# Reordering of the last channel tile in the recurrent stage: gate matmuls, branch Gelu and the first gate-projection product

A Trainium2 kernel in raw Bass, reviewed for correctness before it was run.

## The reference

~~~python
import jax, jax.numpy as jnp
from jax import lax
import numpy as np
D_MODEL = 1024
BATCH = 1
SEQ = 1024
DEPTH = 1
DEC_BATCH = 1
DEC_SEQ = 64
PAST_LEN = 2048
CHUNK = 64
D_RNN = 1024
N_RNN_HEADS = 16
RNN_BLOCK = D_RNN // N_RNN_HEADS
CONV_W = 4
LRU_C = 8.0
N_HEADS = 16
HEAD_DIM = 64
D_ATTN = N_HEADS * HEAD_DIM
Q_BLOCK = 128
N_GROUPS = 4
EXPERTS_PER_GROUP = 8
N_EXPERTS = N_GROUPS * EXPERTS_PER_GROUP
TOP_K = 2
D_EXPERT = 512
MOE_BLOCK = 128
EPS = 1e-6
NEG_INF = -1e30
D_IN = 2 * D_RNN + 3 * D_ATTN + N_HEADS + 2 * D_MODEL
SPLIT_POINTS = (D_RNN, 2 * D_RNN, 2 * D_RNN + D_ATTN, 2 * D_RNN + 2 * D_ATTN, 2 * D_RNN + 3 * D_ATTN,
                2 * D_RNN + 3 * D_ATTN + N_HEADS, 2 * D_RNN + 3 * D_ATTN + N_HEADS + D_MODEL)
kernel_name = "hawk_fox_hier_moe_stream_step"
def _rmsnorm(x, g):
    xf = x.astype(jnp.float32)
    y = xf * lax.rsqrt(jnp.mean(xf * xf, axis=-1, keepdims=True) + EPS)
    return (y * g.astype(jnp.float32)).astype(x.dtype)
def _lru_combine(left, right):
    a1, b1 = left
    a2, b2 = right
    return a1 * a2, a2 * b1 + b2
def _rg_lru(u, h0, w_a, b_a, w_x, b_x, lru_lambda):
    B, T, _ = u.shape
    ub = u.reshape(B, T, N_RNN_HEADS, RNN_BLOCK)
    r = jax.nn.sigmoid((jnp.einsum('bthi,hij->bthj', ub, w_a).reshape(B, T, D_RNN) + b_a).astype(jnp.float32))
    i = jax.nn.sigmoid((jnp.einsum('bthi,hij->bthj', ub, w_x).reshape(B, T, D_RNN) + b_x).astype(jnp.float32))
    log_a = -LRU_C * r * jax.nn.softplus(-lru_lambda.astype(jnp.float32))
    a = jnp.exp(log_a)
    b = jnp.sqrt(-jnp.expm1(2.0 * log_a)) * (i * u.astype(jnp.float32))
    b = b.at[:, 0].add(a[:, 0] * h0.astype(jnp.float32))
    _, h = lax.associative_scan(_lru_combine, (a, b), axis=1)
    return h, h[:, -1]
def _fox_attention(q, k, v, c_q, c_k, past):
    B, T, H, DH = q.shape
    qb = min(Q_BLOCK, T)
    nb = T // qb
    k_pos = jnp.arange(k.shape[1])
    ckT = c_k.transpose(0, 2, 1)[:, :, None, :]
    scale = HEAD_DIM ** -0.5
    def block(args):
        q_blk, cq_blk, q_pos = args
        s = jnp.einsum('bqhd,bkhd->bhqk', q_blk, k).astype(jnp.float32) * scale
        s = s + cq_blk.astype(jnp.float32).transpose(0, 2, 1)[..., None] - ckT
        s = jnp.where(k_pos[None, :] <= q_pos[:, None], s, NEG_INF)
        p = jax.nn.softmax(s, axis=-1)
        return jnp.einsum('bhqk,bkhd->bqhd', p.astype(v.dtype), v)
    q_r = q.reshape(B, nb, qb, H, DH).transpose(1, 0, 2, 3, 4)
    cq_r = c_q.reshape(B, nb, qb, H).transpose(1, 0, 2, 3)
    pos_r = (past + jnp.arange(T)).reshape(nb, qb)
    out = lax.map(block, (q_r, cq_r, pos_r))
    return out.transpose(1, 0, 2, 3, 4).reshape(B, T, H, DH)
def _grouped_experts(xf, eid, gate, w_gate_e, w_up_e, w_down_e):
    N, D = xf.shape
    A = N * TOP_K
    flat_e = eid.reshape(-1)
    order = jnp.argsort(flat_e)
    se = flat_e[order]
    tok = (order // TOP_K).astype(jnp.int32)
    counts = jnp.bincount(flat_e, length=N_EXPERTS)
    padded = (counts + MOE_BLOCK - 1) // MOE_BLOCK * MOE_BLOCK
    start = jnp.cumsum(counts) - counts
    pend = jnp.cumsum(padded)
    pstart = pend - padded
    dest = pstart[se] + jnp.arange(A) - start[se]
    nblk = (A + MOE_BLOCK - 1) // MOE_BLOCK + N_EXPERTS
    R = nblk * MOE_BLOCK
    row_tok = jnp.full((R,), N, jnp.int32).at[dest].set(tok)
    row_gate = jnp.zeros((R,), xf.dtype).at[dest].set(gate.reshape(-1)[order].astype(xf.dtype))
    blk_e = jnp.minimum(jnp.searchsorted(pend, jnp.arange(nblk) * MOE_BLOCK, side='right'), N_EXPERTS - 1)
    xpad = jnp.concatenate([xf, jnp.zeros((1, D), xf.dtype)], axis=0)
    xb = xpad[row_tok].reshape(nblk, MOE_BLOCK, D)
    def expert_block(args):
        xblk, e = args
        hdn = jax.nn.silu(xblk @ w_gate_e[e]) * (xblk @ w_up_e[e])
        return hdn @ w_down_e[e]
    yb = lax.map(expert_block, (xb, blk_e)).reshape(R, D)
    y = jnp.zeros((N + 1, D), xf.dtype).at[row_tok].add(yb * row_gate[:, None])
    return y[:N]
def _hier_moe(h, w_route_group, b_route_group, w_route_expert, b_route_expert, w_gate_e, w_up_e, w_down_e):
    B, T, D = h.shape
    xf = h.reshape(-1, D)
    N = xf.shape[0]
    g_logits = (xf @ w_route_group).astype(jnp.float32) + b_route_group.astype(jnp.float32)
    g_prob = jax.nn.softmax(g_logits, axis=-1)
    grp = jnp.argmax(g_logits, axis=-1)
    g_w = jnp.take_along_axis(g_prob, grp[:, None], axis=1)
    e_logits = ((xf @ w_route_expert).astype(jnp.float32) + b_route_expert.astype(jnp.float32)).reshape(N, N_GROUPS, EXPERTS_PER_GROUP)
    e_in = jnp.take_along_axis(e_logits, grp[:, None, None], axis=1)[:, 0]
    top_v, top_i = lax.top_k(e_in, TOP_K)
    gate = jax.nn.softmax(top_v, axis=-1) * g_w
    eid = grp[:, None] * EXPERTS_PER_GROUP + top_i
    return _grouped_experts(xf, eid, gate, w_gate_e, w_up_e, w_down_e).reshape(B, T, D)
def _layer(x, conv_hist, h0, k_hist, v_hist, lf_hist,
           norm1_g, w_in, conv_w, conv_b, w_a, b_a, w_x, b_x, lru_lambda, b_f, q_norm_g, k_norm_g,
           w_rnn_out, w_attn_out, w_o, norm2_g, w_route_group, b_route_group, w_route_expert, b_route_expert,
           w_gate_e, w_up_e, w_down_e):
    B, T, _ = x.shape
    P = k_hist.shape[1]
    xn = _rmsnorm(x, norm1_g)
    z = xn @ w_in
    u_x, u_g, q, k, v, f_logit, g_rnn, g_attn = jnp.split(z, SPLIT_POINTS, axis=-1)
    conv_in = jnp.concatenate([conv_hist.astype(u_x.dtype), u_x], axis=1)
    conv_out = lax.conv_general_dilated(conv_in, conv_w.astype(u_x.dtype)[:, None, :], (1,), 'VALID',
                                        dimension_numbers=('NWC', 'WIO', 'NWC'),
                                        feature_group_count=D_RNN) + conv_b
    new_conv = conv_in[:, -(CONV_W - 1):]
    h_seq, h_last = _rg_lru(conv_out, h0, w_a, b_a, w_x, b_x, lru_lambda)
    rnn_y = (jax.nn.gelu(u_g) * h_seq.astype(x.dtype)) @ w_rnn_out
    q = _rmsnorm(q.reshape(B, T, N_HEADS, HEAD_DIM), q_norm_g)
    k = _rmsnorm(k.reshape(B, T, N_HEADS, HEAD_DIM), k_norm_g)
    v = v.reshape(B, T, N_HEADS, HEAD_DIM)
    lf = jax.nn.log_sigmoid(f_logit.astype(jnp.float32) + b_f.astype(jnp.float32))
    k_all = jnp.concatenate([k_hist.astype(k.dtype), k], axis=1)
    v_all = jnp.concatenate([v_hist.astype(v.dtype), v], axis=1)
    c_all = jnp.cumsum(jnp.concatenate([lf_hist.astype(jnp.float32), lf], axis=1), axis=1)
    attn = _fox_attention(q, k_all, v_all, c_all[:, P:], c_all, P)
    attn_y = attn.reshape(B, T, D_ATTN) @ w_attn_out
    x = x + (jax.nn.sigmoid(g_rnn) * rnn_y + jax.nn.sigmoid(g_attn) * attn_y) @ w_o
    x = x + _hier_moe(_rmsnorm(x, norm2_g), w_route_group, b_route_group, w_route_expert, b_route_expert,
                      w_gate_e, w_up_e, w_down_e)
    return x, new_conv, h_last, k, v, lf
def setup_inputs(seed: int = 0) -> dict:
    key = jax.random.key(seed)
    ks = jax.random.split(key, 32)
    n = jax.random.normal
    L = DEPTH
    u = jax.random.uniform(ks[14], (L, D_RNN), minval=0.9, maxval=0.999)
    a0 = u ** (1.0 / LRU_C)
    return {
        "x_prompt": n(ks[0], (BATCH, SEQ, D_MODEL), jnp.float32),
        "x_sample": n(ks[1], (DEC_BATCH, DEC_SEQ, D_MODEL), jnp.float32),
        "cache_k": n(ks[2], (L, DEC_BATCH, PAST_LEN, N_HEADS, HEAD_DIM), jnp.float32),
        "cache_v": n(ks[3], (L, DEC_BATCH, PAST_LEN, N_HEADS, HEAD_DIM), jnp.float32),
        "cache_logf": jax.nn.log_sigmoid(3.0 + n(ks[4], (L, DEC_BATCH, PAST_LEN, N_HEADS), jnp.float32)),
        "state_conv": n(ks[5], (L, DEC_BATCH, CONV_W - 1, D_RNN), jnp.float32),
        "state_rglru": 0.5 * n(ks[6], (L, DEC_BATCH, D_RNN), jnp.float32),
        "norm1_g": 1.0 + 0.05 * n(ks[7], (L, D_MODEL), jnp.float32),
        "w_in": n(ks[8], (L, D_MODEL, D_IN), jnp.float32) * D_MODEL ** -0.5,
        "conv_w": n(ks[9], (L, CONV_W, D_RNN), jnp.float32) * CONV_W ** -0.5,
        "conv_b": 0.01 * n(ks[10], (L, D_RNN), jnp.float32),
        "w_a": n(ks[11], (L, N_RNN_HEADS, RNN_BLOCK, RNN_BLOCK), jnp.float32) * RNN_BLOCK ** -0.5,
        "b_a": 0.01 * n(ks[12], (L, D_RNN), jnp.float32),
        "w_x": n(ks[13], (L, N_RNN_HEADS, RNN_BLOCK, RNN_BLOCK), jnp.float32) * RNN_BLOCK ** -0.5,
        "b_x": 0.01 * n(ks[15], (L, D_RNN), jnp.float32),
        "lru_lambda": jnp.log(a0) - jnp.log1p(-a0),
        "b_f": 3.0 + 0.1 * n(ks[16], (L, N_HEADS), jnp.float32),
        "q_norm_g": 1.0 + 0.05 * n(ks[17], (L, HEAD_DIM), jnp.float32),
        "k_norm_g": 1.0 + 0.05 * n(ks[18], (L, HEAD_DIM), jnp.float32),
        "w_rnn_out": n(ks[19], (L, D_RNN, D_MODEL), jnp.float32) * D_RNN ** -0.5,
        "w_attn_out": n(ks[20], (L, D_ATTN, D_MODEL), jnp.float32) * D_ATTN ** -0.5,
        "w_o": n(ks[21], (L, D_MODEL, D_MODEL), jnp.float32) * D_MODEL ** -0.5,
        "norm2_g": 1.0 + 0.05 * n(ks[22], (L, D_MODEL), jnp.float32),
        "w_route_group": n(ks[23], (L, D_MODEL, N_GROUPS), jnp.float32) * D_MODEL ** -0.5,
        "b_route_group": 0.01 * n(ks[24], (L, N_GROUPS), jnp.float32),
        "w_route_expert": n(ks[25], (L, D_MODEL, N_EXPERTS), jnp.float32) * D_MODEL ** -0.5,
        "b_route_expert": 0.01 * n(ks[26], (L, N_EXPERTS), jnp.float32),
        "w_gate_e": n(ks[27], (L, N_EXPERTS, D_MODEL, D_EXPERT), jnp.float32) * D_MODEL ** -0.5,
        "w_up_e": n(ks[28], (L, N_EXPERTS, D_MODEL, D_EXPERT), jnp.float32) * D_MODEL ** -0.5,
        "w_down_e": n(ks[29], (L, N_EXPERTS, D_EXPERT, D_MODEL), jnp.float32) * D_EXPERT ** -0.5,
    }
def reference(x_prompt, x_sample, cache_k, cache_v, cache_logf, state_conv, state_rglru,
              norm1_g, w_in, conv_w, conv_b, w_a, b_a, w_x, b_x, lru_lambda, b_f, q_norm_g, k_norm_g,
              w_rnn_out, w_attn_out, w_o, norm2_g, w_route_group, b_route_group, w_route_expert, b_route_expert,
              w_gate_e, w_up_e, w_down_e):
    Bp = x_prompt.shape[0]
    yp, ys = x_prompt, x_sample
    kp, vp, lfp, cvp, hp = [], [], [], [], []
    kss, vss, lfs, cvs, hs = [], [], [], [], []
    for l in range(DEPTH):
        lp = (norm1_g[l], w_in[l], conv_w[l], conv_b[l], w_a[l], b_a[l], w_x[l], b_x[l], lru_lambda[l], b_f[l],
              q_norm_g[l], k_norm_g[l], w_rnn_out[l], w_attn_out[l], w_o[l], norm2_g[l],
              w_route_group[l], b_route_group[l], w_route_expert[l], b_route_expert[l],
              w_gate_e[l], w_up_e[l], w_down_e[l])
        yp, c1, h1, k1, v1, f1 = _layer(
            yp, jnp.zeros((Bp, CONV_W - 1, D_RNN), yp.dtype), jnp.zeros((Bp, D_RNN), jnp.float32),
            jnp.zeros((Bp, 0, N_HEADS, HEAD_DIM), yp.dtype), jnp.zeros((Bp, 0, N_HEADS, HEAD_DIM), yp.dtype),
            jnp.zeros((Bp, 0, N_HEADS), jnp.float32), *lp)
        ys, c2, h2, k2, v2, f2 = _layer(
            ys, state_conv[l], state_rglru[l], cache_k[l], cache_v[l], cache_logf[l], *lp)
        kp.append(k1); vp.append(v1); lfp.append(f1); cvp.append(c1); hp.append(h1)
        kss.append(k2); vss.append(v2); lfs.append(f2); cvs.append(c2); hs.append(h2)
    return (yp, ys,
            jnp.stack(kp), jnp.stack(vp), jnp.stack(lfp), jnp.stack(cvp), jnp.stack(hp),
            jnp.stack(kss), jnp.stack(vss), jnp.stack(lfs), jnp.stack(cvs), jnp.stack(hs))
_drawn_inputs = setup_inputs
def setup_inputs(seed=0):
    import zlib
    import numpy as np
    out = dict(_drawn_inputs(seed))
    spreads = {}
    factors = {'cache_logf': 3.377,
     'b_a': 8.0,
     'b_x': 8.0,
     'q_norm_g': 2.942,
     'b_route_expert': 4.407,
     'b_route_group': 7.313}
    for name, (base, spread) in spreads.items():
        noise = np.random.default_rng([zlib.crc32(name.encode()), seed]).standard_normal(out[name].shape)
        drawn = base * np.exp(spread * noise) if base else spread * noise
        out[name] = __import__('jax').numpy.asarray(drawn.astype(out[name].dtype))
    for name, factor in factors.items():
        out[name] = (out[name] * factor).astype(out[name].dtype)
    return out
~~~

## The kernel before

This version passed the check below.

Parts that the change does not touch are left out, as marked.

~~~python
import concourse.bass as bass
from concourse import mybir
from contextlib import ExitStack
F32 = mybir.dt.float32
F32R = mybir.dt.float32r
BF16 = mybir.dt.bfloat16
I32 = mybir.dt.int32
U32 = mybir.dt.uint32
ALU = mybir.AluOpType
ACT = mybir.ActivationFunctionType
X_AXIS = mybir.AxisListType.X
P = 128
D = 1024
KT = D // P
T_PROMPT, T_SAMPLE, PAST = 1024, 64, 2048
T_ALL = T_PROMPT + T_SAMPLE
PT = T_PROMPT // P
NT = PT + 1
T_PAD = NT * P
CHUNKS = ((0, 512), (512, 512), (1024, T_SAMPLE))
BANK = 512
N_THIRDS, THIRD = 3, 364
T_WIDE = N_THIRDS * THIRD
CONV_W = 4
LRU_C = 8.0
HEADS, HD = 16, 64
PAIRS = HEADS // 2
PAST_TILES = PAST // P
KV_SAMPLE = PAST + T_SAMPLE
GROUPS, PER_GROUP = 4, 8
EXPERTS = GROUPS * PER_GROUP
F_EXP = 512
FT = F_EXP // P
TOP_K = 2
CAP = 96
OVER_MAX = TOP_K * T_ALL // CAP
BLOCKS_MAX = (EXPERTS + OVER_MAX + 1) // 2 * 2
SLOTS = BLOCKS_MAX * CAP
EPS = 1e-6
NEG = -1e30
QKV = 3 * P
COL_X, COL_G, COL_Q, COL_K, COL_V = 0, D, 2 * D, 3 * D, 4 * D
COL_F = 5 * D
COL_GATE_RNN = COL_F + HEADS
COL_GATE_ATTN = COL_GATE_RNN + D
V_NORM1, V_CONV, V_CONVB, V_BA, V_BX, V_LAM, V_H0, V_HIST = 0, 1, 5, 6, 7, 8, 9, 10
V_NORM2, N_VEC = 13, 14
class Chain:
    def __init__(self, eng, sem, base=0):
        self.eng, self.sem, self.base, self.n = eng, sem, base, 0
    def __call__(self, ins, tell=None):
        self.n += 1
        ins.then_inc(self.sem, 1)
        self.eng.wait_ge(self.sem, self.base + self.n)
        if tell is not None:
            self.eng.sem_inc(tell, 1)
    def ended(self, per_pass):
# ... lines 58 to 79 left out
def normalize(nc, g):
    with ExitStack() as ctx:
        sb = lambda name, shape, dt=F32: ctx.enter_context(nc.sbuf_tensor(name, shape, dt))
# ... lines 83 to 90 left out
        turned = ctx.enter_context(nc.psum_tensor("turned", [P, 2, KT, P], F32))
        vec_ps = ctx.enter_context(nc.psum_tensor("vec_ps", [P, P], F32))
# ... lines 93 to 193 left out
def forget_gates(nc, g):
    with ExitStack() as ctx:
        sb = lambda name, shape, dt=F32: ctx.enter_context(nc.sbuf_tensor(name, shape, dt))
# ... lines 197 to 205 left out
        f_ps = ctx.enter_context(nc.psum_tensor("f_ps", [P, BANK], F32))
        new_ps = ctx.enter_context(nc.psum_tensor("new_ps", [HEADS, 3 * BANK], F32))
        past_ps = ctx.enter_context(nc.psum_tensor("past_ps", [HEADS, PAST], F32))
# ... lines 209 to 214 left out
        F = NT * HEADS
# ... lines 216 to 308 left out
def recurrent(nc, g):
    GATE_UNITS = 2 * len(CHUNKS)
    Y_CLEARS = 3
    Y_ROWS = (SLOTS - (EXPERTS - 1) * CAP) // (KT * Y_CLEARS)
    assert Y_ROWS <= P and Y_ROWS * Y_CLEARS * KT == SLOTS - (EXPERTS - 1) * CAP
    with ExitStack() as ctx:
        sb = lambda name, shape, dt=F32: ctx.enter_context(nc.sbuf_tensor(name, shape, dt))
        w_x, w_g = g.raw_x, sb("r_wg", [P, KT, P])
        wx_split, wg_split = g.split_x, [sb(f"r_wg_{part}", [P, KT, P], F32R) for part in ("hi", "lo")]
        bd = sb("r_bd", [P, 2, P])
        y_sb = sb("y_sb", [P, T_WIDE])
        zrows = sb("zrows", [P, D])
        warm = sb("r_warm", [P, 1])
        H = CONV_W - 1
        conv_in = sb("conv_in", [P, H + T_PROMPT + H + T_SAMPLE])
        u_sb, r_sb, i_sb, a_sb, th_sb, v_sb, h_sb = (sb(n, [P, T_ALL]) for n in
                                                     ("u_sb", "r_sb", "i_sb", "a_sb", "th_sb", "v_sb", "h_sb"))
        gel = sb("gel", [P, T_WIDE])
        tails = sb("tails", [P, 2 * H + 2, KT])
        tails_T = sb("tails_T", [P, P])
        ux_ps = g.ux_ps
        ug_ps = ctx.enter_context(nc.psum_tensor("ug_ps", [P, N_THIRDS, BANK], F32))
        gate_ps = ctx.enter_context(nc.psum_tensor("gate_ps", [P, 2, BANK], F32))
        sem = g.sem
        x_loaded, g_loaded, bd_loaded, bd_cleared = g.x_loaded, sem("rg_loaded"), sem("bd_loaded"), sem("bd_cleared")
        x_rounded, g_rounded, x_split, g_split = g.x_rounded, sem("rg_rounded"), g.x_split, sem("rg_split")
        y_stored, y_free, zrows_ready = sem("y_stored"), sem("y_free"), sem("zrows_ready")
        ux_ready, ug_ready, conv_ready = sem("ux_ready"), sem("ug_ready"), sem("conv_in_ready")
        u_ready, gate_ready, gate_taken = sem("u_ready"), sem("gate_ready"), sem("gate_taken")
        ri_ready, at_ready, gel_ready, var_ready, std_ready, step_done = (sem("ri_ready"), sem("at_ready"), sem("gel_ready"),
                                                                          sem("var_ready"), sem("std_ready"), sem("step_done"))
        chain_v, chain_a, chain_e = sem("r_chain_v"), sem("r_chain_a"), sem("r_chain_e")
        tails_ready, tails_turned, tails_kept, tails_stored = sem("tails_ready"), sem("tails_turned"), sem("tails_kept"), sem("tails_stored")
        chain_u, chain_i = sem("r_chain_u"), sem("r_chain_i")
        V_STEPS, U_STEPS, A_STEPS = 9, 10, 10
        with nc.Block() as block:
            @block.sync
            def _(sp):
# ... lines 347 to 360 left out
                with sp.Fori(0, KT - 1) as c:
                    sp.wait_ge(x_split, c + 1)
                    alone(sp, g)
                    load_x(c + 1)
                    sp.wait_ge(g_split, c + 1)
                    alone(sp, g)
                    load_g(c + 1)
                    sp.wait_ge(gate_ready, c * GATE_UNITS + GATE_UNITS)
                    alone(sp, g)
                    load_bd(c + 1)
                sp.wait_ge(x_split, KT)
                sp.dma_start(w_x[:, :, :], g.w_in_k[:, :, COL_GATE_RNN:COL_GATE_RNN + P]).then_inc(g.gate_loaded, 16)
                sp.wait_ge(g.gate_split, KT + 1)
                sp.dma_start(w_x[:, :, :], g.w_in_k[:, :, COL_GATE_RNN + P:COL_GATE_RNN + 2 * P]).then_inc(g.gate_loaded, 16)
                sp.wait_ge(tails_kept, 1)
# ... lines 376 to 383 left out
            def _(pool):
                nc.gpsimd.memset(zrows[:, :], 0.0).then_inc(zrows_ready, 1)
                pool.wait_ge(zrows_ready, 1)
                with pool.Fori(0, KT) as c:
                    pool.wait_ge(ux_ready, c + 1)
                    alone(pool, g)
                    for j in range(Y_CLEARS):
                        pool.dma_start(g.slot_y[bass.ds(c * (Y_CLEARS * Y_ROWS) + ((EXPERTS - 1) * CAP + j * Y_ROWS), Y_ROWS), :],
                                       zrows[0:Y_ROWS, :]).then_inc(g.slots_cleared, 16)
                    pool.wait_ge(step_done, c + 2)
                    alone(pool, g)
                    pool.dma_start(g.y_T[bass.ds(c, 1)].rearrange("o p t -> (o p) t"), y_sb[:, :]).then_inc(y_stored, 16)
                    pool.wait_ge(y_stored, c * 16 + 16)
                    pool.sem_inc(y_free, 1)
                pool.wait_ge(g.slots_cleared, 16 * KT * Y_CLEARS)
            @block.tensor
            def _(pe):
                def third_of(out, w, j):
                    for k in range(KT):
                        last = product(nc, out[:, j, 0:THIRD], [part[:, k, :] for part in w],
                                       [part[:, k, j * THIRD:(j + 1) * THIRD] for part in (g.xh, g.xl)], k == 0, k == KT - 1)
                    return last
                def gate_unit(c, m):
                    if m == 0:
                        pe.wait_ge(bd_loaded, c * 64 + 64)
                        pe.wait_ge(u_ready, c + 1)
                    c0, n = CHUNKS[m % 3]
                    pe.wait_ge(gate_taken, c * GATE_UNITS + max(m - 1, 0) + 1)
                    nc.tensor.matmul(gate_ps[:, m % 2, 0:n], bd[:, m // 3, :], u_sb[:, c0:c0 + n],
                                     start=True, stop=True).then_inc(gate_ready, 1)
                def branch(c):
                    pe.wait_ge(g_split, c + 1)
                    pe.wait_ge(gel_ready, c + 1)
                    for j in range(N_THIRDS):
                        last = third_of(ug_ps, wg_split, j)
                    last.then_inc(ug_ready, 1)
                def next_input(c, split, split_at, told):
                    pe.wait_ge(split, split_at)
                    pe.wait_ge(conv_ready, c + 2)
                    for j in range(N_THIRDS):
                        last = third_of(ux_ps, wx_split, j)
                        if j == N_THIRDS - 1:
                            last.then_inc(told, 1)
                        for m in range(j * 2, j * 2 + 2):
                            gate_unit(c, m)
                for free in (conv_ready, gel_ready, gate_taken):
                    pe.sem_inc(free, 1)
                pe.wait_ge(x_split, 1)
                for j in range(N_THIRDS):
                    last = third_of(ux_ps, wx_split, j)
                last.then_inc(ux_ready, 1)
                with pe.Fori(0, KT - 1) as c:
                    branch(c)
                    next_input(c, x_split, c + 2, ux_ready)
                branch(KT - 1)
                next_input(KT - 1, g.gate_split, KT + 1, g.gate_ready)
                pe.wait_ge(tails_ready, 1)
                nc.tensor.transpose(ug_ps[0:(2 * H + 2) * KT, 0, 0:P], tails[:, :, :].rearrange("p j c -> p (j c)"),
                                    g.ident[:, :]).then_inc(tails_turned, 1)
            @block.scalar
            def _(act):
                def round_x(c):
                    act.wait_ge(x_loaded, c * 16 + 16)
                    nc.scalar.copy(wx_split[0][:, :, :], w_x[:, :, :]).then_inc(x_rounded, 1)
                def round_g(c):
                    act.wait_ge(g_loaded, c * 16 + 16)
                    nc.scalar.copy(wg_split[0][:, :, :], w_g[:, :, :]).then_inc(g_rounded, 1)
                def take_input(c):
                    chain = Chain(act, chain_i, c * (2 * H))
                    hist = lambda j: g.chan[:, bass.ds(c + (V_HIST + j) * KT, 1)]
                    act.wait_ge(ux_ready, c + 1)
                    chain(nc.scalar.copy(conv_in[:, H:H + 2 * THIRD].rearrange("p (j t) -> p j t", t=THIRD), ux_ps[:, 0:2, 0:THIRD]))
                    chain(nc.scalar.copy(conv_in[:, H + 2 * THIRD:H + T_PROMPT], ux_ps[:, 2, 0:T_PROMPT - 2 * THIRD]))
                    chain(nc.scalar.copy(conv_in[:, 2 * H + T_PROMPT:], ux_ps[:, 2, T_PROMPT - 2 * THIRD:T_ALL - 2 * THIRD]))
                    for j in range(H):
                        at = H + T_PROMPT + j
                        chain(nc.scalar.copy(conv_in[:, at:at + 1], hist(j)), conv_ready if j == H - 1 else None)
                    chain.ended(2 * H)
                def round_gate():
                    act.wait_ge(g.gate_loaded, KT * 16 + 16)
                    nc.scalar.copy(wx_split[0][:, :, :], w_x[:, :, :]).then_inc(g.gate_rounded, 1)
                def step(c, more, after):
                    chain = Chain(act, chain_a, c * A_STEPS)
                    vec = lambda v: g.chan[:, bass.ds(c + v * KT, 1)]
                    act.wait_ge(ug_ready, c + 1)
                    if more:
                        round_g(c + 1)
                    chain(nc.scalar.activation(warm[:, :], g.ident[:, 0:1], ACT.Sigmoid))
                    def unit(m):
                        c0, n = CHUNKS[m % 3]
                        act.wait_ge(gate_ready, c * GATE_UNITS + m + 1)
                        dst = (r_sb, i_sb)[m // 3]
                        alone(act, g)
                        chain(nc.scalar.activation(dst[:, c0:c0 + n], gate_ps[:, m % 2, 0:n], ACT.Sigmoid,
                                                   bias=vec(V_BA + m // 3)), gate_taken)
                    unit(0)
                    unit(1)
                    act.wait_ge(step_done, c + 1)
                    alone(act, g)
                    chain(nc.scalar.activation(gel[:, :].rearrange("p (j t) -> p j t", t=THIRD), ug_ps[:, :, 0:THIRD],
                                               ACT.Gelu_apprx_tanh), gel_ready)
                    chain(nc.scalar.activation(warm[:, :], g.ident[:, 0:1], ACT.Sigmoid))
                    unit(2)
                    unit(3)
                    if more:
                        take_input(c + 1)
                    unit(4)
                    unit(5)
                    act.sem_inc(ri_ready, 1)
                    lam = g.decay[:, bass.ds(c, 1)]
                    alone(act, g)
                    nc.scalar.activation(a_sb[:, :], r_sb[:, :], ACT.Exp, scale=lam).then_inc(at_ready, 1)
                    nc.scalar.activation(th_sb[:, :], r_sb[:, :], ACT.Tanh, scale=lam).then_inc(at_ready, 1)
                    if after is not None:
                        after()
                    act.wait_ge(var_ready, c + 1)
                    chain(nc.scalar.activation(v_sb[:, :], v_sb[:, :], ACT.Sqrt, scale=-1.0), std_ready)
                    chain.ended(A_STEPS)
                round_g(0)
                take_input(0)
                round_x(1)
                with act.Fori(0, KT - 2) as c:
                    step(c, True, lambda: round_x(c + 2))
                step(KT - 2, True, round_gate)
                step(KT - 1, False, None)
                act.wait_ge(g.gate_ready, KT + 1)
                nc.scalar.activation(g.sig[:, 0, :].rearrange("p (j t) -> p j t", t=THIRD), ux_ps[:, :, 0:THIRD], ACT.Sigmoid)\
                    .then_inc(g.sig_ready, 1)
                act.wait_ge(g.gate_loaded, KT * 16 + 32)
                nc.scalar.copy(wx_split[0][:, :, :], w_x[:, :, :]).then_inc(g.gate_rounded, 1)
            @block.vector
            def _(dve):
                v = nc.vector
                edge = Chain(dve, chain_e)
                edge(v.memset(bd[:, :, :], 0.0), bd_cleared)
                edge(v.memset(conv_in[:, 0:H], 0.0))
                edge(v.memset(y_sb[:, T_ALL:T_WIDE], 0.0))
                def rest_x(c):
                    dve.wait_ge(x_rounded, c + 1)
                    v.tensor_tensor(wx_split[1][:, :, :], w_x[:, :, :], wx_split[0][:, :, :], ALU.subtract).then_inc(x_split, 1)
                def rest_g(c):
                    dve.wait_ge(g_rounded, c + 1)
                    v.tensor_tensor(wg_split[1][:, :, :], w_g[:, :, :], wg_split[0][:, :, :], ALU.subtract).then_inc(g_split, 1)
                def convolve(c):
                    chain = Chain(dve, chain_u, c * U_STEPS)
                    vec = lambda k: g.chan[:, bass.ds(c + k * KT, 1)]
                    dve.wait_ge(conv_ready, c + 2)
                    parts = ((0, T_PROMPT, 0), (T_PROMPT, T_SAMPLE, H + T_PROMPT))
                    for dst, n, src in parts:
# ... lines 533 to 542 left out
                def rest_gate():
                    dve.wait_ge(g.gate_rounded, KT + 1)
                    v.tensor_tensor(wx_split[1][:, :, :], w_x[:, :, :], wx_split[0][:, :, :], ALU.subtract).then_inc(g.gate_split, 1)
                def step(c, more, after):
                    chain = Chain(dve, chain_v, c * V_STEPS)
                    vec = lambda k: g.chan[:, bass.ds(c + k * KT, 1)]
                    if more:
                        rest_g(c + 1)
                    dve.wait_ge(ri_ready, c + 1)
                    chain(v.tensor_tensor(i_sb[:, :], i_sb[:, :], u_sb[:, :], ALU.mult))
                    if more:
                        convolve(c + 1)
                    dve.wait_ge(at_ready, c * 2 + 2)
                    chain(v.tensor_tensor(v_sb[:, :], a_sb[:, :], a_sb[:, :], ALU.mult))
                    chain(v.scalar_tensor_tensor(v_sb[:, :], v_sb[:, :], 1.0, th_sb[:, :], ALU.add, ALU.mult), var_ready)
                    if after is not None:
                        after()
                    dve.wait_ge(std_ready, c + 1)
# ... lines 561 to 565 left out
                    for n, at in enumerate((T_PROMPT - 1, T_ALL - 1)):
                        chain(v.tensor_copy(tails[:, 2 * H + n, bass.ds(c, 1)], h_sb[:, at:at + 1]))
                    dve.wait_ge(gel_ready, c + 2)
                    dve.wait_ge(y_free, c + 1)
                    chain(v.tensor_tensor(y_sb[:, 0:T_ALL], gel[:, 0:T_ALL], h_sb[:, :], ALU.mult), step_done)
                    chain.ended(V_STEPS)
                dve.sem_inc(step_done, 1)
                dve.sem_inc(y_free, 1)
                rest_g(0)
# ... lines 575 to 581 left out
                dve.wait_ge(g.gate_rounded, KT + 2)
                v.tensor_tensor(wx_split[1][:, :, :], w_x[:, :, :], wx_split[0][:, :, :], ALU.subtract).then_inc(g.gate_split, 1)
                dve.wait_ge(tails_turned, 1)
                edge(v.tensor_copy(tails_T[0:(2 * H + 2) * KT, :], ug_ps[0:(2 * H + 2) * KT, 0, 0:P]), tails_kept)
def project(nc, g, sems, call, branch, w_out, gate_col, add, tag):
    with ExitStack() as ctx:
        sb = lambda name, shape, dt=F32: ctx.enter_context(nc.sbuf_tensor(tag + name, shape, dt))
# ... lines 589 to 592 left out
        b_raw = b_parts[1][:, :, :].bitcast(F32)
        gate_ps = g.ux_ps
        proj_ps = ctx.enter_context(nc.psum_tensor(tag + "_proj_ps", [P, N_THIRDS, BANK], F32))
        (g_loaded, p_loaded, b_loaded, g_rounded, p_rounded, b_rounded, g_split, p_split, b_split,
         gate_ready, proj_ready, sig_ready, proj_taken, chain_v) = sems
        before = call * KT
        LOADS = (slice(0, 1), slice(1, 2), slice(2, 4), slice(4, 6), slice(6, 8))
        load_of = lambda k: next(n for n, ks in enumerate(LOADS) if k < ks.stop)
        b_count = lambda n: (16 * PAIRS if n >= 2 else 0) + 16 * (LOADS[n].stop - LOADS[n].start) * (call + 1)
        V_BEFORE = call * KT
        thirds = lambda ap: ap.rearrange("p (j t) -> p j t", t=THIRD)
        w_out_k = w_out[0].rearrange("(k p) n -> p k n", p=P)
        with nc.Block() as block:
# ... lines 606 to 629 left out
            def _(pe):
                def one_product(out, w, x):
                    for j in range(N_THIRDS):
                        for k in range(KT):
                            last = product(nc, out[:, j, 0:THIRD], [part[:, k, :] for part in w],
                                           [part[:, k, j * THIRD:(j + 1) * THIRD] for part in x], k == 0, k == KT - 1)
                    return last
                if call == 0:
                    pe.sem_inc(sig_ready, 1)
                    pe.sem_inc(proj_taken, 1)
                def gate(c):
                    pe.wait_ge(g_split, before + c + 1)
                    pe.wait_ge(sig_ready, before + c + 1)
                    one_product(gate_ps, wg_split, (g.xh, g.xl)).then_inc(gate_ready, 1)
                def proj(c):
                    pe.wait_ge(p_split, before + c + 1)
                    pe.wait_ge(proj_taken, before + c + 1)
                    for k in range(KT):
                        pe.wait_ge(b_split, before + k + 1)
                        for j in range(N_THIRDS):
                            last = product(nc, proj_ps[:, j, 0:THIRD], [part[:, k, :] for part in wp_split],
                                           [part[:, k, j * THIRD:(j + 1) * THIRD] for part in b_parts], k == 0, k == KT - 1)
                    last.then_inc(proj_ready, 1)
                if call == 0:
# ... lines 654 to 659 left out
            def _(act):
# ... lines 661 to 663 left out
                def round_p(c):
                    act.wait_ge(p_loaded, (before + c) * 16 + 16)
                    nc.scalar.copy(wp_split[0][:, :, :], w_raw[:, :, :]).then_inc(p_rounded, 1)
                def step(c, more):
                    act.wait_ge(gate_ready, before + c + 1)
                    act.wait_ge(b_split, before + KT)
                    act.wait_ge(proj_taken, before + c + 1)
                    nc.scalar.activation(thirds(sig), gate_ps[:, :, 0:THIRD], ACT.Sigmoid).then_inc(sig_ready, 1)
                    if more:
                        round_g(c + 1)
                        act.wait_ge(proj_ready, before + c + 1)
# ... lines 675 to 689 left out
            def _(dve):
# ... lines 691 to 697 left out
                V_STEPS = 2 if add else 1
                def step(c, more):
                    chain = Chain(dve, chain_v, V_BEFORE + c * V_STEPS)
                    if more:
                        rest_g(c + 1)
                    elif call == 0:
                        dve.wait_ge(g.x_rounded, 1)
                        v.tensor_tensor(wg_split[1][:, :, :], w_raw[:, :, :], wg_split[0][:, :, :], ALU.subtract).then_inc(g.x_split, 1)
                    dve.wait_ge(proj_ready, before + c + 1)
                    dve.wait_ge(sig_ready, before + c + 2)
                    m = g.mT[:, bass.ds(c, 1), 0:T_WIDE].rearrange("p o t -> p (o t)")
                    if add:
                        chain(v.tensor_tensor(thirds(sig), thirds(sig), proj_ps[:, :, 0:THIRD], ALU.mult))
                        chain(v.tensor_tensor(m, m, sig, ALU.add), proj_taken)
                    else:
                        chain(v.tensor_tensor(thirds(m), thirds(sig), proj_ps[:, :, 0:THIRD], ALU.mult), proj_taken)
                    chain.ended(V_STEPS)
                    if more:
                        rest_p(c + 1)
                if call == 0:
# ... lines 718 to 726 left out
def project_last(nc, g, sems, branch, w_out, gate_col):
    with ExitStack() as ctx:
        sb = lambda name, shape, dt=F32: ctx.enter_context(nc.sbuf_tensor("pr" + name, shape, dt))
# ... lines 730 to 732 left out
        b_raw = b_parts[1][:, :, :].bitcast(F32)
        gate_ps = g.ux_ps
        proj_ps = ctx.enter_context(nc.psum_tensor("pr_proj_ps", [P, N_THIRDS, BANK], F32))
        (g_loaded, p_loaded, b_loaded, g_rounded, p_rounded, b_rounded, g_split, p_split, b_split,
         gate_ready, proj_ready, sig_ready, proj_taken, chain_v) = sems
        before, V_STEPS = KT, 2
        LOADS = (slice(0, 1), slice(1, 2), slice(2, 4), slice(4, 6), slice(6, 8))
        load_of = lambda k: next(n for n, ks in enumerate(LOADS) if k < ks.stop)
        b_count = lambda n: (16 * PAIRS if n >= 2 else 0) + 16 * (LOADS[n].stop - LOADS[n].start) * 2
        thirds = lambda ap: ap.rearrange("p (j t) -> p j t", t=THIRD)
        w_out_k = w_out[0].rearrange("(k p) n -> p k n", p=P)
        assert KT == 8
        with nc.Block() as block:
            @block.sync
            def _(sp):
# ... lines 748 to 762 left out
                load_p(KT - 1)
                sp.wait_ge(gate_ready, before + KT)
                for n in range(W_O_LOADS):
                    ks = slice(n * KT // W_O_LOADS, (n + 1) * KT // W_O_LOADS)
# ... lines 767 to 770 left out
            def _(pe):
                def gate(c):
                    pe.wait_ge(g_split, before + c + 1)
                    pe.wait_ge(sig_ready, before + c + 1)
                    for j in range(N_THIRDS):
                        for k in range(KT):
                            last = product(nc, gate_ps[:, j, 0:THIRD], [part[:, k, :] for part in wg_split],
                                           [part[:, k, j * THIRD:(j + 1) * THIRD] for part in (g.xh, g.xl)], k == 0, k == KT - 1)
                    last.then_inc(gate_ready, 1)
                def proj(c):
                    pe.wait_ge(p_split, before + c + 1)
                    pe.wait_ge(proj_taken, before + c + 1)
                    for k in range(KT):
                        pe.wait_ge(b_split, before + k + 1)
                        for j in range(N_THIRDS):
                            last = product(nc, proj_ps[:, j, 0:THIRD], [part[:, k, :] for part in wp_split],
                                           [part[:, k, j * THIRD:(j + 1) * THIRD] for part in b_parts], k == 0, k == KT - 1)
                    last.then_inc(proj_ready, 1)
                with pe.Fori(0, KT - 1) as c:
# ... lines 790 to 793 left out
            def _(act):
# ... lines 795 to 800 left out
                def squash(c, odd):
                    act.wait_ge(gate_ready, before + c + 1)
                    act.wait_ge(proj_taken, before + c)
                    nc.scalar.activation(thirds(sig[:, odd, :]), gate_ps[:, :, 0:THIRD], ACT.Sigmoid).then_inc(sig_ready, 1)
                def step(c, odd, more=True):
                    act.wait_ge(proj_ready, before + c)
                    round_p(c)
                    squash(c + 1, 1 - odd)
                    if more:
                        round_g(c + 2)
                round_p(0)
# ... lines 812 to 824 left out
            def _(dve):
# ... lines 826 to 832 left out
                def join(c, odd):
# ... lines 834 to 836 left out
                    m = g.mT[:, bass.ds(c, 1), 0:T_WIDE].rearrange("p o t -> p (o t)")
                    chain(v.tensor_tensor(thirds(sig[:, odd, :]), thirds(sig[:, odd, :]), proj_ps[:, :, 0:THIRD], ALU.mult))
                    chain(v.tensor_tensor(m, m, sig[:, odd, :], ALU.add), proj_taken)
                    chain.ended(V_STEPS)
                def step(c, odd, more=True):
                    join(c - 1, 1 - odd)
                    rest_p(c)
                    if more:
                        rest_g(c + 2)
                rest_p(0)
# ... lines 847 to 857 left out
W_O_LOADS = 4
def attend(nc, g):
    UNITS = [(0, 0), (1, 0), (0, 1), (1, 1)]
    STEPS = [(u, j) for u in range(4) for j in range(4 * (UNITS[u][1] + 1))]
    NS = len(STEPS)
    last_step = lambda u: max(s for s in range(NS) if STEPS[s][0] == u)
    MAXES = [(u, t, c0) for u in range(4) for t in range(4 * UNITS[u][1], 4 * UNITS[u][1] + 4) for c0 in range(0, (t + 1) * P, BANK)]
    NM = len(MAXES)
    first_max = lambda u: min(n for n in range(NM) if MAXES[n][0] == u)
    end_max = lambda u: max(n for n in range(NM) if MAXES[n][0] == u) + 1
    PROJECT_STEPS = 18
    HALVES, NORMS = ((0, 4), (4, NT)), ((0, 2), (2, 4), (4, 6), (6, NT))
    BATCHES = PT // 2
    CHUNKS_S = PAST // BANK + 1
    TAIL = CHUNKS_S - 1
    OUTS = 1
    LAST_NORM = 3
    KV_STORES = (2, 4)
    HALF = PT // 2
    SLOTS = {0: ((), (("qk0", 2), ("max", 4))), 1: ((("max", 5),), (("max", 6), ("norm", 3))),
# ... lines 878 to 889 left out
    FIRST_MAXES = 4
    NO_TURN = ("max", "out", "mean", "root", "norm", "w", "sum")
    later = lambda item: item[0] in ("mean", "root", "w") or item == ("rows", 0) or (item[0] == "norm" and item[1] < LAST_NORM) or \
        (item[0] == "max" and item[1] < FIRST_MAXES) or (item[0] in ("qk0", "qk1") and item[1] < BATCHES // 2)
    items = lambda s, part, ahead: [e for e in SLOTS[s][part] if ahead or not later(e)]
    max_count = lambda i, n: FIRST_MAXES + i * NM + (n - FIRST_MAXES) % NM
    def turns_of(ahead):
        order = [e for s in range(NS) for part in range(2) for e in items(s, part, ahead) if e[0] not in NO_TURN]
        return {use: m for m, use in enumerate(order)}
    TURNS, TURNS_LAST = turns_of(True), turns_of(False)
    USES = len(TURNS)
    FIRST_USES = BATCHES + 1
# ... lines 902 to 904 left out
    with ExitStack() as ctx:
        sb = lambda name, shape, dt=F32: ctx.enter_context(nc.sbuf_tensor(name, shape, dt))
# ... lines 907 to 931 left out
        max_ps = ctx.enter_context(nc.psum_tensor("max_ps", [P, BANK], F32))
        st_ps = [ctx.enter_context(nc.psum_tensor(f"st_ps{b}", [P, BANK], F32)) for b in range(2)]
        out_ps = [ctx.enter_context(nc.psum_tensor(f"out_ps{b}", [P, BANK], F32)) for b in range(2)]
        turn_ps = ctx.enter_context(nc.psum_tensor("turn_ps", [P, 2, BANK], F32))
        proj_ps = ctx.enter_context(nc.psum_tensor("proj_ps", [P, BANK], F32))
# ... lines 937 to 957 left out
        NP = CHUNKS_S
        with nc.Block() as block:
            @block.sync
            def _(sp):
# ... lines 962 to 991 left out
                for done in g.early:
                    sp.sem_clear(done)
                def step(i, ahead, more):
                    if more:
                        sp.wait_ge(w_split, i * 3 + 6)
# ... lines 997 to 1017 left out
            def _(pool):
# ... lines 1019 to 1062 left out
                for c in range(2):
                    for h in range(2):
                        copy_high(0, h, c)
                def step(i, more):
                    def weighed(s):
                        pool.wait_ge(pv_done, i * NS + s + 1)
# ... lines 1069 to 1320 left out
            def _(act):
# ... lines 1322 to 1374 left out
                round_w(1, 2)
                def step(i, ahead, more):
                    use = TURNS if ahead else TURNS_LAST
                    def exp(s):
# ... lines 1379 to 1467 left out
            def _(dve):
# ... lines 1469 to 1523 left out
                V_FIRST = 2 * 2 + 2 * LAST_NORM
                V_STEPS = 2 * 2 + 2 * BATCHES + 2 * 4 * OUTS + 2 * NP + 1 + 4 + NP + 2
# ... lines 1526 to 1627 left out
class RouteTables:
    def __init__(self, nc, ctx):
        OVER = BLOCKS_MAX - EXPERTS
        sb = lambda name, shape, dt=F32: ctx.enter_context(nc.sbuf_tensor("t_" + name, shape, dt, side="right"))
# ... lines 1632 to 1637 left out
def merge(nc, g, x1, xn2, logits, tables):
    R = GROUPS + EXPERTS
    with ExitStack() as ctx:
        sb = lambda name, shape, dt=F32: ctx.enter_context(nc.sbuf_tensor("m_" + name, shape, dt))
# ... lines 1642 to 1648 left out
        prod = ctx.enter_context(nc.psum_tensor("m_prod", [P, 2, D], F32))
        turn_ps = ctx.enter_context(nc.psum_tensor("m_turn", [P, KT, P], F32))
        logit_ps = ctx.enter_context(nc.psum_tensor("m_logits", [P, NT, R], F32))
# ... lines 1652 to 1787 left out
def route(nc, g, w, s, tables, logits, gates, slots, passes, expert_of, tokens):
    OVER = BLOCKS_MAX - EXPERTS
    WIDE = tokens.shape[1]
    with ExitStack() as ctx:
        sb = lambda name, shape, dt=F32: ctx.enter_context(nc.sbuf_tensor("q_" + name, shape, dt))
# ... lines 1793 to 1812 left out
        counts_ps = ctx.enter_context(nc.psum_tensor("q_counts", [P, 2, BANK], F32))
        tokens_ps = ctx.enter_context(nc.psum_tensor("q_tokens", [CAP, WIDE], F32))
# ... lines 1815 to 1818 left out
        W = NT * EXPERTS
# ... lines 1820 to 1949 left out
PIECES, PIECE, RING = 6, 2048, 3
class ExpertWeights:
    def __init__(self, nc, g, ctx):
        self.raw = [ctx.enter_context(nc.sbuf_tensor(f"e_raw{c}", [P, PIECE], F32)) for c in range(PIECES)]
# ... lines 1954 to 1963 left out
class ExpertParts:
    def __init__(self, nc, g, ctx):
        sb = lambda name, shape, dt=F32: ctx.enter_context(nc.sbuf_tensor("e_" + name, shape, dt))
# ... lines 1967 to 1969 left out
def experts(nc, g, w, s, passes, expert_of, tokens, x1, gates, slots):
    with ExitStack() as ctx:
        sb = lambda name, shape, dt=F32: ctx.enter_context(nc.sbuf_tensor("e_" + name, shape, dt))
# ... lines 1973 to 1983 left out
        xT_ps = ctx.enter_context(nc.psum_tensor("e_xT_ps", [P, 2, BANK], F32))
        hT_ps = ctx.enter_context(nc.psum_tensor("e_hT_ps", [P, BANK], F32))
        gate_ps = ctx.enter_context(nc.psum_tensor("e_gate_ps", [CAP, F_EXP], F32))
        up_ps = ctx.enter_context(nc.psum_tensor("e_up_ps", [CAP, F_EXP], F32))
        y_ps = ctx.enter_context(nc.psum_tensor("e_y_ps", [CAP, D], F32))
# ... lines 1989 to 1998 left out
        with nc.Block() as block:
            @block.sync
            def _(sp):
                def load_in(e, split):
                    for c in range(4):
                        sp.wait_ge(wh_ready, split + c + 1)
                        sp.wait_ge(wl_ready, split + c + 1)
                        alone(sp, g)
                        w.load(sp, g, c, e)
# ... lines 2008 to 2243 left out
def back(nc, g, rest):
    with ExitStack() as ctx:
        sb = lambda name, shape, dt=F32: ctx.enter_context(nc.sbuf_tensor(name, shape, dt, side="right"))
# ... lines 2247 to 2257 left out
_INS = ["x_prompt", "x_sample", "cache_k", "cache_v", "cache_logf", "state_conv", "state_rglru", "norm1_g", "w_in",
# ... lines 2259 to 2261 left out
_OUTS = [("out_y_p", (1, T_PROMPT, D)), ("out_y_s", (1, T_SAMPLE, D)),
# ... lines 2263 to 2268 left out
def layer(nc, ctx, a):
# ... lines 2270 to 2276 left out
    sb = lambda name, shape, dt=F32: ctx.enter_context(nc.sbuf_tensor(name, shape, dt))
    g.sem = lambda name: ctx.enter_context(nc.semaphore(name))
    g.early, early = [], ExitStack()
    def early_sem(name):
        g.early.append(early.enter_context(nc.semaphore(name)))
# ... lines 2282 to 2284 left out
    def middle_sem(name):
        g.middle.append(middle.enter_context(nc.semaphore(name)))
# ... lines 2287 to 2291 left out
    g.normed = nc.dram_tensor("normed", [T_ALL, D], F32, kind="Internal").ap()
    g.slot_y = nc.dram_tensor("slot_y", [SLOTS, D], F32, kind="Internal").ap()
    g.c_rows = nc.dram_tensor("c_rows", [HEADS, 3, T_PROMPT], F32R, kind="Internal").ap()
    g.c_stream = nc.dram_tensor("c_stream", [2, HEADS, KV_SAMPLE], F32R, kind="Internal").ap()
    g.which = nc.dram_tensor("which_rows", [4, P], F32R, kind="Internal").ap()
# ... lines 2297 to 2301 left out
    g.mT = ctx.enter_context(nc.sbuf_tensor("mT", [P, KT, T_PAD], F32, side="right"))
# ... lines 2303 to 2305 left out
    g.xl = rest.enter_context(nc.sbuf_tensor("xl", [P, KT, T_PAD], F32R))
# ... lines 2307 to 2310 left out
    g.y_T = nc.dram_tensor("y_T", [KT, P, T_WIDE], F32, kind="Internal").ap()
    g.attn_T = nc.dram_tensor("attn_T", [KT, P, T_WIDE], F32, kind="Internal").ap()
    with ExitStack() as front:
        normalize(nc, g)
        with nc.sbuf_tensor("w_raw0", [P, KT, P], F32) as raw0, nc.sbuf_tensor("w_raw1", [P, KT, P], F32) as raw1, \
                nc.sbuf_tensor("w_qkv_hi", [P, KT, QKV], F32R) as hi, nc.sbuf_tensor("w_qkv_lo", [P, KT, QKV], F32R) as lo:
# ... lines 2317 to 2325 left out
        g.raw_x = front.enter_context(nc.sbuf_tensor("r_wx", [P, KT, P], F32))
        g.split_x = [front.enter_context(nc.sbuf_tensor(f"r_wx_{part}", [P, KT, P], F32R)) for part in ("hi", "lo")]
        banks = front.enter_context(ExitStack())
        g.ux_ps = banks.enter_context(nc.psum_tensor("ux_ps", [P, N_THIRDS, BANK], F32))
        g.x_loaded, g.x_rounded, g.x_split = g.sem("rx_loaded"), g.sem("rx_rounded"), g.sem("rx_split")
        g.gate_loaded, g.gate_rounded, g.gate_split, g.gate_ready, g.sig_ready = sems[0], sems[3], sems[6], sems[9], sems[11]
        g.sig = front.enter_context(nc.sbuf_tensor("gate_sig", [P, 2, T_WIDE], F32))
# ... lines 2333 to 2338 left out
def kernel(**inputs):
# ... lines 2340 to 2344 left out
    for name in _INS:
        arrays[name] = np.ascontiguousarray(inputs[name])
        aps[name] = nc.dram_tensor(name, arrays[name].shape, F32, kind="ExternalInput").ap()
    for name, shape in _OUTS:
        aps[name] = nc.dram_tensor(name, shape, F32, kind="ExternalOutput").ap()
# ... lines 2350 to 2354 left out
~~~

## The change

In the last of the eight channel tiles there is no next input tile to compute, so the six small gate matmuls no longer need to be interleaved with a large product. The tensor engine now issues them straight after the last branch product and computes the first gate-projection product into `ux_ps` afterwards. The scalar engine postpones the last Gelu until after Exp and Tanh, so the gate sigmoids and the decay reach the vector engine sooner, and the Gelu runs while the vector engine forms the variance. Tiles 0 to 6 keep their order.

~~~diff
--- before.py
+++ after.py
@@ -416,15 +416,15 @@
                     pe.wait_ge(gel_ready, c + 1)
                     for j in range(N_THIRDS):
                         last = third_of(ug_ps, wg_split, j)
                     last.then_inc(ug_ready, 1)
-                def next_input(c, split, split_at, told):
-                    pe.wait_ge(split, split_at)
+                def next_input(c):
+                    pe.wait_ge(x_split, c + 2)
                     pe.wait_ge(conv_ready, c + 2)
                     for j in range(N_THIRDS):
                         last = third_of(ux_ps, wx_split, j)
                         if j == N_THIRDS - 1:
-                            last.then_inc(told, 1)
+                            last.then_inc(ux_ready, 1)
                         for m in range(j * 2, j * 2 + 2):
                             gate_unit(c, m)
                 for free in (conv_ready, gel_ready, gate_taken):
                     pe.sem_inc(free, 1)
@@ -433,11 +433,17 @@
                     last = third_of(ux_ps, wx_split, j)
                 last.then_inc(ux_ready, 1)
                 with pe.Fori(0, KT - 1) as c:
                     branch(c)
-                    next_input(c, x_split, c + 2, ux_ready)
+                    next_input(c)
                 branch(KT - 1)
-                next_input(KT - 1, g.gate_split, KT + 1, g.gate_ready)
+                for m in range(GATE_UNITS):
+                    gate_unit(KT - 1, m)
+                pe.wait_ge(g.gate_split, KT + 1)
+                pe.wait_ge(conv_ready, KT + 1)
+                for j in range(N_THIRDS):
+                    last = third_of(ux_ps, wx_split, j)
+                last.then_inc(g.gate_ready, 1)
                 pe.wait_ge(tails_ready, 1)
                 nc.tensor.transpose(ug_ps[0:(2 * H + 2) * KT, 0, 0:P], tails[:, :, :].rearrange("p j c -> p (j c)"),
                                     g.ident[:, :]).then_inc(tails_turned, 1)
             @block.scalar
@@ -475,14 +481,17 @@
                         dst = (r_sb, i_sb)[m // 3]
                         alone(act, g)
                         chain(nc.scalar.activation(dst[:, c0:c0 + n], gate_ps[:, m % 2, 0:n], ACT.Sigmoid,
                                                    bias=vec(V_BA + m // 3)), gate_taken)
+                    def gelu():
+                        act.wait_ge(step_done, c + 1)
+                        alone(act, g)
+                        chain(nc.scalar.activation(gel[:, :].rearrange("p (j t) -> p j t", t=THIRD), ug_ps[:, :, 0:THIRD],
+                                                   ACT.Gelu_apprx_tanh), gel_ready)
                     unit(0)
                     unit(1)
-                    act.wait_ge(step_done, c + 1)
-                    alone(act, g)
-                    chain(nc.scalar.activation(gel[:, :].rearrange("p (j t) -> p j t", t=THIRD), ug_ps[:, :, 0:THIRD],
-                                               ACT.Gelu_apprx_tanh), gel_ready)
+                    if more:
+                        gelu()
                     chain(nc.scalar.activation(warm[:, :], g.ident[:, 0:1], ACT.Sigmoid))
                     unit(2)
                     unit(3)
                     if more:
@@ -493,8 +502,10 @@
                     lam = g.decay[:, bass.ds(c, 1)]
                     alone(act, g)
                     nc.scalar.activation(a_sb[:, :], r_sb[:, :], ACT.Exp, scale=lam).then_inc(at_ready, 1)
                     nc.scalar.activation(th_sb[:, :], r_sb[:, :], ACT.Tanh, scale=lam).then_inc(at_ready, 1)
+                    if not more:
+                        gelu()
                     if after is not None:
                         after()
                     act.wait_ge(var_ready, c + 1)
                     chain(nc.scalar.activation(v_sb[:, :], v_sb[:, :], ACT.Sqrt, scale=-1.0), std_ready)
~~~

## The check

The check is the build for the chip, then a run in the instruction-level simulator with its race detector on. The run must end, and the outputs must be finite and agree with the reference within bounds. The ways it can end:

A. it passes
B. a data race: two accesses to the same memory (SBUF, PSUM or DRAM) that nothing orders, a PSUM bank conflict among them
C. a semaphore race: a wait that different increments can meet, or an increment or clear that is not ordered with a wait and can change what the wait sees
D. deadlock or hang: instructions wait on each other for ever, whether the build finds the cycle, the simulator stops, or the run times out
E. NaN or inf turns up in an output or on the way
F. wrong values: finite, but they differ from the reference by more than the check allows
G. a read of memory that was never written or still holds another tile's data, or an access out of bounds
H. the build refuses the kernel: no space, an operand or instruction that the hardware rules do not allow, or a check of the builder such as low-precision accumulation
I. the chip stops the program with an error

## The review, before the run

Only c = KT-1 = 7 changes order. For c < 7, `next_input(c)` inlines the former arguments (`x_split`, c+2, `ux_ready`) and `if more: gelu()` stands where the Gelu stood.

**`gate_ps`, two banks.** PE writes it and ACT reads it. `gate_unit(7, m)` waits for `gate_taken` at 42 + max(m-1, 0) + 1. PE seeds 1 and tiles 0–6 add 42, so m = 0 and 1 pass at 43, when all earlier units are taken. For m = 2 the wait is 44, which is unit 0 of this tile, the previous reader of that bank. ACT waits for `gate_ready` at 42 + m + 1. PE and ACT are therefore never in the same bank together.

**Ordering lost with the interleave.** The gate units used to come after the waits on `g.gate_split` and `conv_ready`. They do not need those waits:
- They read `bd`, covered by `bd_loaded` 512.
- They read `u_sb`, covered by `u_ready` 8 from the convolution in DVE step 6.
- No later convolution overwrites `u_sb`, and `load_bd` ends at tile 7.

**`ux_ps` and `wx_split`.** The moved product still waits for `g.gate_split` KT+1 and `conv_ready` KT+1 = 9, which is the seed plus `take_input` 0..7. So ACT has finished reading `ux_ps`. ACT's next rounding into `wx_split[0]` follows its wait for `g.gate_ready` KT+1, and DVE's write of `wx_split[1]` follows `gate_rounded` KT+2. Both come after the product. `last.then_inc(g.gate_ready, 1)` raises it once, as before. `ux_ready` still reaches 8 (one plus seven), which is all that pool and `take_input` ask.

**`ug_ps`, the place that deserves the least trust.** The Gelu now reads its three banks much later, and the tails transpose overwrites one of them.
- That transpose waits for `tails_ready`. The increment is not shown, but it has to follow the tail copies of DVE step 7.
- If it comes after that step returns, it also follows `dve.wait_ge(gel_ready, c + 2)`, which is 9. The count is one seed plus eight Gelus, so 9 means the last Gelu has completed (`chain` waits before `tell`).
- The copies inside `step` carry no tell, and `after` is called before the tail copies, so neither can raise it early.
- No further `branch` writes `ug_ps`. `branch(7)` waits for `gel_ready` 8, met by the Gelu of tile 6.

**`gel`.** The Gelu overwrites it after `step_done` 8, which is the seed plus steps 0–6 and so includes DVE's last read. DVE reads the new values after `gel_ready` 9.

**Deadlock.** ACT runs six units, `ri_ready`, Exp, Tanh, Gelu, then waits for `var_ready`.
- The Gelu needs only DVE step 6.
- `var_ready` needs `ri_ready` and `at_ready` 16, both given before the Gelu.
- DVE asks for `gel_ready` 9 only after `std_ready`, and ACT has issued the Gelu by then.
- PE reaches the gate units without needing anything from ACT's step 7. Its later wait for `gate_split` is met in step 6, where `round_gate` and `rest_gate` run.
- There is no cycle.

**Chain counts.** In both arms the chain holds two warm-ups, six units, one Gelu and one Sqrt, which is 10 = `A_STEPS`. `chain_a` is raised and awaited only by ACT, in order. Exp and Tanh use `at_ready`, whose count is unchanged.

**Overlap on ACT.** Gelu follows Exp and Tanh without a wait on them. It touches `gel` and `ug_ps`, they touch `r_sb`, `a_sb` and `th_sb`, and nothing is shared.

**Shapes, numerics, space.** Access patterns, dtypes and start flags are the same. PSUM is 3+3+2 = 8 banks, as before. Activation order affects table loads, which the compiler places (the Trainium skill, "ScalarE: Activation LUTs"). The second warm-up in the last tile is redundant but harmless.

Chances: A 93%, B 2%, C 1%, D 2%, E 0.5%, F 0.5%, G 0.5%, H 0.5%, I 0%.

Forecast: A

## The result

The version failed with a data race.

~~~text
RaceCondition: Single-core race (core 0)
WRITE(i_sb) without proper synchronization with prior op READ(i_sb) which is DVE instruction #1065, but this WRITE is only synchronized with DVE instructions through #1062.
Prior Instruction I-6714 : DVE TensorScalarPtr wait:S[r_chain_v]>=58 out=[dt.float32@h_sb_set:[[1088, 128], [1, 1024]]] in=[dt.float32@a_sb_set:[[1088, 128], [1, 1024]], 0, dt.float32@i_sb_set:[[1088, 128], [1, 1024]]] op0=AluOpType.mult reverse0=False op1=AluOpType.add reverse1=False apply_transpose=False is_tensor_scalar_addr=False is_scalar_tensor_tensor=True is_tensor_tensor_scan=True negate_second_output=False  update:S[r_chain_v]++1
Current Instruction I-6445 : ACT Activation out=[dt.float32@i_sb_set:[[1088, 128], [1, 512]]] in=[dt.float32@gate_ps_set+512:[[1024, 128], [1, 512]], dt.float32@chan_set+63:[[112, 128], [1, 1]], 1, 0] func=ActivationFunctionType.Sigmoid  update:S[r_chain_a]++1
~~~

## The repair

A later version passed the same check. Against the failing version:

~~~diff
--- before.py
+++ after.py
@@ -472,18 +472,20 @@
                     chain = Chain(act, chain_a, c * A_STEPS)
                     vec = lambda v: g.chan[:, bass.ds(c + v * KT, 1)]
                     act.wait_ge(ug_ready, c + 1)
                     if more:
                         round_g(c + 1)
                     chain(nc.scalar.activation(warm[:, :], g.ident[:, 0:1], ACT.Sigmoid))
                     def unit(m):
                         c0, n = CHUNKS[m % 3]
                         act.wait_ge(gate_ready, c * GATE_UNITS + m + 1)
+                        if m == 3:
+                            act.wait_ge(step_done, c + 1)
                         dst = (r_sb, i_sb)[m // 3]
                         alone(act, g)
                         chain(nc.scalar.activation(dst[:, c0:c0 + n], gate_ps[:, m % 2, 0:n], ACT.Sigmoid,
                                                    bias=vec(V_BA + m // 3)), gate_taken)
                     def gelu():
                         act.wait_ge(step_done, c + 1)
                         alone(act, g)
                         chain(nc.scalar.activation(gel[:, :].rearrange("p (j t) -> p j t", t=THIRD), ug_ps[:, :, 0:THIRD],
                                                    ACT.Gelu_apprx_tanh), gel_ready)
~~~

## Why

**The fault.** The moved Gelu took its wait with it. Before the change, `act.wait_ge(step_done, c + 1)` stood between `unit(1)` and `unit(2)` in every tile. The wait belongs to the Gelu's own buffer, but on the in-order scalar engine it also held back everything after it, including units 3 to 5, which write `i_sb`, and Exp, which writes `a_sb`. In the last tile `gelu()` now comes after Exp and Tanh, so nothing holds those writes until the vector engine has finished the previous tile.

**The current instruction.** It reads `gate_ps` at offset 512, which is bank 1, and writes columns 0 to 511 of `i_sb`. Among the units that write `i_sb` (m = 3, 4, 5), only m = 3 uses `CHUNKS[0]`, and 3 % 2 = 1. Its bias is `chan` column 63. `vec(V_BA + m // 3)` gives c + 7 · 8, so c = 7. This is `unit(3)` of the last tile.

**The prior instruction.** It is a `TensorScalarPtr` scan that reads `a_sb` and `i_sb` over 1024 columns and waits for `r_chain_v` at 58. The chain's base is c · `V_STEPS`, and 58 = 6 · 9 + 4. It is therefore the fifth chained operation of vector step 6, the prompt scan of tile 6.

**What ACT did know.** Its last wait on the vector engine's tile 6 is `act.wait_ge(var_ready, c + 1)` with c = 6, raised by the third chained operation. The message's "through #1062" fits: the next instructions would be the `after` subtraction, the fourth operation and then the scan, #1065. That reading rests partly on lines left out.

The path through PE adds nothing later. Unit 3's matmul follows `u_ready` 8 and `bd_loaded`, and the convolution behind `u_ready` precedes the variance operations in the vector step. Before the change, PE's last-tile units also came after `pe.wait_ge(split, split_at)` on `g.gate_split`. That would still have fallen short of the scan, so the lost `step_done` wait is the cause.

**Second exposure.** Exp of the last tile writes `a_sb`, which the same scan reads, and in the failing version it too precedes the wait. The message names one conflict only, and this one is not in it. By the shown code `th_sb` and `r_sb` are not exposed. The last shown vector read of `th_sb` is the operation behind `var_ready`, and in the shown code `r_sb` is read only by ACT's Exp and Tanh. This is why units 0 and 1 could always run ahead of the wait.

**The repair.** `if m == 3: act.wait_ge(step_done, c + 1)` restores the order at the first write of `i_sb`. With c = 7 the wait is for 8: one seed and steps 0 to 6. `step_done` is raised by the last chained operation, after its completion and that of every earlier one, so the reported scan and every other chained operation of tile 6 are finished. Units 4 and 5 and Exp follow in ACT's program order, which covers `a_sb` as well.

This is a cure, since it adds the missing dependency. For c below 7 the line repeats a wait the Gelu has already met. In the last tile the Gelu's own wait becomes redundant. No other line differs. The PE reordering stayed and passed.

**Not settled.** The evidence does not show whether the fourth operation also writes `i_sb`, nor whether the scan would have read overwritten values in practice. How much of the intended overlap remains is not shown either; units 0 to 2 may still run early.

## On a chip

It could do harm: ACT's Sigmoid could overwrite `i_sb` while the vector engine's scan of the previous channel tile still reads it, giving finite but wrong hidden states for tile 6. The Trainium skill, "Trainium Architecture — The Big Picture", says that engines run independently and that unsynchronised access to the same memory is a real hazard. Whether the timing would meet on a chip is not run.

## The review in hindsight

For data hazards, the review checked the moved wait only for the buffer of the instruction that moved: "The Gelu overwrites it after `step_done` 8", under `gel`. It assumed that this was all the wait protected. "**Overlap on ACT**" then compared Gelu with Exp and Tanh on one engine and never asked which vector reads of the previous tile those writes had to follow. "**Ordering lost with the interleave**" was asked for PE alone.

The scan itself lies in lines left out, but its existence could be inferred. The shown line `chain(v.tensor_tensor(i_sb[:, :], i_sb[:, :], u_sb[:, :], ALU.mult))` stores a product that no shown line consumes. `V_STEPS` is 9, while six chained operations are shown, so three are hidden, between `dve.wait_ge(std_ready, c + 1)` and the tail copies of `h_sb`. By the reference, the hidden state needs both `a` and that product. Those reads therefore come after `var_ready`, and in `step(KT - 1, False, None)` no ACT wait before `unit(3)` covers them. Listing the writers and later readers of `i_sb` and `a_sb` would have led there. The accounts of `gate_ps`, `ux_ps` and the chain counts agree with the later version, which kept that code and passed.

## What to carry to other kernels

When an instruction moves together with its wait, list every access that used to follow the wait on that engine, because on an in-order queue one wait can protect all of them. For each such buffer, find the last conflicting access on other engines, such as its last reader in the previous trip, and name the wait that still covers it. Here a wait that looked like the Gelu's guard for `gel` was also, by the shown code, the only one that held the writes of `i_sb` and `a_sb` behind the previous tile's scan, and putting it back before the first `i_sb` write passed the check.
